# A change to a kernel

A Trainium2 kernel in Tile. Each change is traced through the code before it is run; then its result is given, and at the end why.

## The inputs

From the reference program:

~~~python
D_MODEL = 1024
BATCH = 1
SEQ = 1024
DEPTH = 1
ROPE_THETA = 10000.0
RMS_EPS = 1e-6
NEG_INF = -1e30
MLA_HEADS = 8
MLA_Q_RANK = 256
MLA_KV_RANK = 128
MLA_NOPE_DIM = 64
MLA_ROPE_DIM = 32
MLA_V_DIM = 64
MLA_QK_DIM = MLA_NOPE_DIM + MLA_ROPE_DIM
MLA_WIDTH = MLA_HEADS * MLA_V_DIM
Q_BLOCK = 128
DIL_CONFIGS = ((128, 1), (512, 4), (2048, 16))
DIL_GROUPS = len(DIL_CONFIGS)
DIL_HEADS_PER_GROUP = 8
DIL_HEAD_DIM = 64
DIL_HEADS = DIL_GROUPS * DIL_HEADS_PER_GROUP
DIL_QKV_WIDTH = DIL_HEADS * DIL_HEAD_DIM
DIL_WIDTH = DIL_HEADS_PER_GROUP * DIL_HEAD_DIM
IN_SPLITS = (MLA_Q_RANK, MLA_KV_RANK, MLA_ROPE_DIM, MLA_WIDTH,
             DIL_QKV_WIDTH, DIL_QKV_WIDTH, DIL_QKV_WIDTH, DIL_WIDTH,
             D_MODEL, D_MODEL)
IN_WIDTH = sum(IN_SPLITS)
kernel_name = "hybrid_mla_dilated_gated_encoder"
_drawn_inputs = setup_inputs
def setup_inputs(seed: int = 0) -> dict:
    key = jax.random.key(seed)
    ks = jax.random.split(key, 14)
    f32 = jnp.float32
    def normal(k, shape, fan_in):
        return jax.random.normal(k, shape, f32) * fan_in ** -0.5
    def gain(k, shape):
        return 1.0 + 0.02 * jax.random.normal(k, shape, f32)
    x = jax.random.normal(ks[0], (BATCH, SEQ, D_MODEL), f32)
    positions = jnp.broadcast_to(jnp.arange(SEQ, dtype=jnp.int32)[None, :], (BATCH, SEQ))
    return {
        "x": x,
        "positions": positions,
        "attn_norm_g": gain(ks[1], (DEPTH, D_MODEL)),
        "w_in": normal(ks[2], (DEPTH, D_MODEL, IN_WIDTH), D_MODEL),
        "b_gate": 0.02 * jax.random.normal(ks[3], (DEPTH, 2 * D_MODEL), f32),
        "mla_q_norm_g": gain(ks[4], (DEPTH, MLA_Q_RANK)),
        "mla_kv_norm_g": gain(ks[5], (DEPTH, MLA_KV_RANK)),
        "w_uq": normal(ks[6], (DEPTH, MLA_Q_RANK, MLA_HEADS * MLA_QK_DIM), MLA_Q_RANK),
        "w_ukv": normal(ks[7], (DEPTH, MLA_KV_RANK, MLA_HEADS * (MLA_NOPE_DIM + MLA_V_DIM)), MLA_KV_RANK),
        "w_o_mla": normal(ks[8], (DEPTH, MLA_WIDTH, D_MODEL), MLA_WIDTH),
        "w_o_dil": normal(ks[9], (DEPTH, DIL_WIDTH, D_MODEL), DIL_WIDTH),
        "w_out": normal(ks[10], (DEPTH, D_MODEL, D_MODEL), D_MODEL),
        "final_norm_g": gain(ks[11], (D_MODEL,)),
    }
def setup_inputs(seed=0):
    import zlib
    import numpy as np
    out = dict(_drawn_inputs(seed))
    spreads = {}
    factors = {'attn_norm_g': 8.0,
     'b_gate': 21.74,
     'mla_q_norm_g': 8.0,
     'mla_kv_norm_g': 8.0,
     'final_norm_g': 8.012}
    for name, (base, spread) in spreads.items():
        noise = np.random.default_rng([zlib.crc32(name.encode()), seed]).standard_normal(out[name].shape)
        drawn = base * np.exp(spread * noise) if base else spread * noise
        out[name] = __import__('jax').numpy.asarray(drawn.astype(out[name].dtype))
    for name, factor in factors.items():
        out[name] = (out[name] * factor).astype(out[name].dtype)
    return out
~~~

## The kernel

This version passes the check below. Parts that the changes do not touch are left out, as marked.

~~~python
from contextlib import ExitStack
import numpy as np
import concourse.bacc as bacc
import concourse.bass as bass
import concourse.tile as tile
from concourse import mybir
from concourse.bass_utils import run_bass_kernel_spmd
F32 = mybir.dt.float32
F32R = mybir.dt.float32r
I32 = mybir.dt.int32
AF = mybir.ActivationFunctionType
ALU = mybir.AluOpType
AX = mybir.AxisListType
PSUM = bass.MemoryType.PSUM
DRAM = bass.MemoryType.DRAM
S = 1024
D = 1024
EPS = 1e-6
NEG = -8e30
MAGIC = 12582912.0
INV_2PI = 0.15915493667125702
C_2PI = (6.28125, 0.0019350051879882812, 3.019915981956753e-07, 2.5579538487363607e-12)
# ... lines 23 to 35 stand in the diff
            next(gen)
        except StopIteration as e:
            return e.value
class Net:
# ... lines 40 to 48 left out
    def dma(self, out, in_):
        out, in_ = (x.bitcast(F32) if x.dtype == F32R else x for x in (out, in_))
        self.nc.sync.dma_start(out=out, in_=in_)
    def mm3(self, out, lh, ll, rh, rl, start, stop, skip=False):
        mm = self.nc.tensor.matmul
        mm(out, lh, rh, start=start, stop=False, skip_group_check=skip)
        mm(out, lh, rl, start=False, stop=False, skip_group_check=skip)
        return mm(out, ll, rh, start=False, stop=stop, skip_group_check=skip)
    def split(self, raw, h, l, sub):
        self.nc.scalar.copy(out=h, in_=raw)
        sub.tensor_tensor(out=l, in0=raw, in1=h.bitcast(F32), op=ALU.subtract)
    def wtile(self, src, wp=None, n=8, bufs=4):
        raw = self.wp.tile([128, 8, 128], F32, name="w_raw")
        wp = wp or self.wp
# ... lines 63 to 71 left out
    def at(self, w, i):
        return tuple(x[:, i % 4] for x in w[i // 4])
    def proj_steps(self, w, half, pool):
        ps = pool.tile([128, 512], F32, name="pj")
        t = slice(half * 512, half * 512 + 512)
        for kc in range(8):
# ... lines 78 to 88 left out
        self.ident, self.ga, self.gq, self.hb, self.iv = c[:, 0:128], c[:, 128:136], c[:, 136:139], c[:, 139:155], c[:64, 155:156]
# ... lines 90 to 96 left out
        for _ in range(3):
# ... lines 98 to 117 left out
    def latent_proj(self, lp, wl, xp, pj):
# ... lines 119 to 125 left out
        for half in range(2):
            ps = [pj.tile([128, 512], F32, name="pj") for _ in range(4)]
            todo = []
            for kc in range(8):
                self.load_x(half, kc, xp)
                if half == 0:
                    raw = wl.tile([128, 416], F32, name="wl_raw", bufs=3)
# ... lines 133 to 159 left out
        pt = pp.tile([128, 512], F32, name="pj")
# ... lines 161 to 191 left out
    def rope(self, pa, pb, cos, sin, tp):
        nc = self.nc
        v = nc.vector
        m = [tp.tile([128, 512], F32, name=f"rope_m{i}") for i in range(4)]
        for mi, (p, tab) in zip(m, ((pa, cos), (pb, sin), (pb, cos), (pa, sin))):
            v.tensor_tensor(out=mi, in0=p, in1=tab, op=ALU.mult)
        nc.gpsimd.tensor_tensor(out=m[0], in0=m[0], in1=m[1], op=ALU.subtract)
        nc.gpsimd.tensor_tensor(out=m[2], in0=m[2], in1=m[3], op=ALU.add)
        return m[0], m[2]
    def up_weights(self, lp):
# ... lines 202 to 206 left out
        for i in range(3):
            raw = lp.tile([128, 1024], F32, name="u_raw")
# ... lines 209 to 212 left out
    def latents(self, up, lp, tp, pj):
# ... lines 214 to 216 left out
        for half in range(2):
            c512 = slice(half * 512, half * 512 + 512)
# ... lines 219 to 234 left out
                pt = pj.tile([128, 512], F32, name="pj")
# ... lines 236 to 241 left out
            cos, sin = self.cos_m[:, c512], self.sin_m[:, c512]
# ... lines 243 to 255 left out
                ps = pj.tile([128, 512], F32, name="pj")
# ... lines 257 to 264 left out
            pa, pb = up_q(slice(512, 640)), up_q(slice(640, 768))
# ... lines 266 to 271 left out
                ps = pj.tile([128, 512], F32, name="pj")
# ... lines 273 to 277 left out
            for t in range(4):
                ps = pj.tile([128, 512], F32, name="pj")
# ... lines 280 to 284 left out
                r0 = half * 512 + t * 128
                self.dma(self.mv[r0:r0 + 128], st.rearrange("p h a d -> p (h a d)"))
    def dil_v(self, g, quad, tp, pj):
        nc, a = self.nc, self.a
        w = []
        for kk in range(2):
            raw = self.wp.tile([128, 4, 256], F32, name="w_raw")
            self.dma(raw, a["wv"][g * 2 + quad, kk])
            for k in range(0, 4, 2):
                wp = (self.wp, self.wpx)[kk]
# ... lines 295 to 298 left out
        for t in range(8):
            ps = pj.tile([128, 512], F32, name="pj")[:, :256]
            for kc in range(8):
                wh, wl = w[kc // 2]
                sl = slice(128 * t, 128 * t + 128)
# ... lines 304 to 306 left out
            if g < 2:
# ... lines 308 to 311 left out
                if g == 0:
                    dst = self.dv[0][128 * t + 64:128 * t + 192, x]
                else:
                    dst = self.dv[1].rearrange("(r m) x -> m r x", r=4)[32 * t:32 * t + 32, :, x]
                self.dma(dst, st.rearrange("p h a d -> p (h a d)"))
            else:
                st = tp.tile([128, 4, 64], F32, name="dv_s2")
                nc.scalar.mul(st, pv, f)
                self.dma(self.dv[2][128 * t:128 * t + 128, quad * 256:quad * 256 + 256], st.rearrange("p h d -> p (h d)"))
    def block_sums(self, sp, tp):
        nc, a = self.nc, self.a
        p = nc.gpsimd
        self.sh = [sp.tile([128, 4, 512], F32R, name=f"s{i}_h") for i in range(4)]
        self.sl = [sp.tile([128, 4, 512], F32R, name=f"s{i}_l") for i in range(4)]
        for kc in range(4):
            y = {}
            for i in range(2):
                for k in range(2):
                    x = y[i, k] = tp.tile([128, 512], F32, name=f"y{i}{k}", bufs=2)
                    c = kc + 4 * k
                    self.dma(x, a["xt"][i, :, c])
                    nc.scalar.mul(x, x, self.ga[:, c:c + 1])
            p.tensor_tensor(out=y[1, 1], in0=y[1, 0], in1=y[1, 1], op=ALU.add)
            p.tensor_tensor(out=y[1, 0], in0=y[0, 0], in1=y[1, 0], op=ALU.subtract)
            p.tensor_tensor(out=y[0, 0], in0=y[1, 1], in1=y[0, 0], op=ALU.subtract)
# ... lines 337 to 449 stand in the diff
        self.dma(z, self.zs[zj][:, c])
        self.nc.vector.tensor_tensor(out=x, in0=x, in1=z, op=ALU.mult)
        self.split(x, br[0][:, j, c], br[1][:, j, c], self.nc.gpsimd)
# ... lines 453 to 466 stand in the diff
                    yield
            while todo:
                while not self.dil_done:
                    yield
# ... lines 471 to 477 stand in the diff
        bp = right("brm", self.brm_pool)
        self.brm = [bp.tile([128, 4, S], F32R, name=f"brm_{c}") for c in "hl"]
        x_tile = lambda: self.ot.tile([128, 512], F32, name="br_x")
        t_tile = lambda: self.ot.tile([128, 512], F32, name="gate")
        todo = [(j, half) for j in range(3) for half in range(2)]
        for dt in range(8):
            if dt % 2 == 0:
                w = self.wtile(a["wod"][dt // 2])
            for half in range(2):
                c = slice(512 * half, 512 * half + 512)
                t, ps = yield from self.o_proj(1, dt, half, w, dt % 2 * 4, range(4), self.brd, t_tile(), pj)
                m1[dt, half] = self.m1_pool.tile([128, 512], F32, name=f"m1_{dt}{half}")
                nc.vector.scalar_tensor_tensor(out=m1[dt, half], in0=t, scalar=1.0, in1=ps, op0=ALU.add, op1=ALU.mult)
                if todo and todo[0][0] < self.mla_done:
                    j, h2 = todo.pop(0)
                    self.piece(self.ma, j, h2, j, self.brm, x_tile(), t_tile())
                yield
        while todo:
            while todo[0][0] >= self.mla_done:
# ... lines 497 to 511 left out
    def o_proj(self, i, dt, half, w, w0, js, br, t, pp, w3=None):
        c = slice(512 * half, 512 * half + 512)
        ps = pp.tile([128, 512], F32, name="pj")
        self.dma(t, self.gt[8 * i + dt][:, c])
        for j in js:
            wh, wl = self.at(w3, dt) if j == 3 and w3 else self.at(w, w0 + j)
# ... lines 518 to 521 left out
    def mla_attention(self, ap, pp):
        nc = self.nc
        v = nc.vector
        for pair in range(4):
# ... lines 526 to 528 left out
            for hh in range(2):
# ... lines 530 to 539 left out
                for u in range(4):
# ... lines 541 to 558 left out
                    for cp in range(4):
                        pt = pp.tile([128, 512], F32, name="pt", bufs=NB_PT)
                        for c2 in range(2):
                            for b2 in range(2):
                                kc = cp * 2 + c2
# ... lines 564 to 567 left out
                        pl = ap.tile([128, 512], F32R, name="pt_l", bufs=2)
                        self.split(pt, ph, pl, v)
                        for c2 in range(2):
                            kc = cp * 2 + c2
# ... lines 572 to 588 left out
        tp = pp.tile([128, 512], F32, name="pt", bufs=NB_PT)
        nc.tensor.transpose(tp[:8, :128], d.rearrange("p h b -> p (h b)"), self.ident)
        ds = ap.tile([128, 512], F32, name="av_t", bufs=2)[:8, :128]
        nc.scalar.copy(out=ds, in_=tp[:8, :128])
        self.dma(self.mr[pair, half].rearrange("h (b t) -> (h b) t", t=128), ds)
        r = ap.tile([128, 512], F32, name="bc", bufs=NB_BC)
        for hh in range(2):
# ... lines 596 to 610 left out
    def av_sum(self, av, out, ap, view=None):
        nc = self.nc
        t = ap.tile([128, 512], F32, name="av_t", bufs=2)[:64]
        nc.scalar.copy(out=t, in_=av[64:128])
# ... lines 615 to 617 left out
        nc.vector.tensor_tensor(out=out, in0=i0, in1=i1, op=ALU.add)
    def soft_block(self, s, mask, p, st, g, hh, b):
        nc = self.nc
        nm, den = st[:, g, 0, hh, b:b + 1], st[:, g, 1, hh, b:b + 1]
        nc.vector.tensor_tensor_reduce(out=p, in0=s, in1=mask, op0=ALU.add, op1=ALU.min, scale=-0.125, scalar=3e38, accum_out=nm)
        nc.scalar.activation(out=p, in_=p, func=AF.Exp, scale=-1.0, bias=nm, accum_out=den)
    def dil_head(self, g, h, hh, st, num, ap, pp):
        nc = self.nc
        mm = nc.tensor.matmul
        out = slice(64 * hh, 64 * hh + 64)
        pad = 128 if g == 0 else 0
        nch = 9 if g == 0 else 8
# ... lines 630 to 638 stand in the diff
            p = ap.tile([128, 512], F32, name="p", bufs=3)
            for i in range(2):
                b = u * 2 + i
                o = slice(256 * i, 256 * i + 256)
                qs = slice(128 * b, 128 * b + 128)
                ks = slice(128 * b, 128 * b + 256) if g == 0 else slice(256 * u, 256 * u + 256)
# ... lines 645 to 647 left out
                self.soft_block(s[:, o], mask, p[:, o], st, g, hh, b)
            self.feed(FEED[2 * g])
            pt = pp.tile([128, 512], F32, name="pt", bufs=NB_PT)
            order = ((0, 0), (1, 0), (0, 1), (1, 1)) if g == 0 else ((0, 0), (0, 1), (1, 0), (1, 1))
            for n, (c, i) in enumerate(order):
                self.anchor = nc.tensor.transpose(pt[:, 128 * n:128 * n + 128], p[:, 256 * i + 128 * c:256 * i + 128 * c + 128], self.ident)
            self.feed(FEED[2 * g + 1])
            if u % 2 == 0:
                av = pp.tile([128, 512], F32, name="av", bufs=NB_AV)
# ... lines 657 to 665 left out
            else:
# ... lines 667 to 670 left out
                for c in range(2):
                    for n, x in enumerate((th, tl)):
# ... lines 673 to 679 left out
    def dil_classes(self, pair, st, num, ap, pp):
# ... lines 681 to 685 left out
        qz = []
        for hh in range(2):
            h = 2 * pair + hh
            q = self.op.tile([128, 8, 2, 64], F32, name="op_b", bufs=2)
# ... lines 690 to 697 stand in the diff
            self.dma(vz[r, :, hh], self.dv[2].rearrange("(j u) x -> j u x", u=16)[:, :, c])
        nm, den = (st[:, 2, i].rearrange("p h b -> p b h") for i in range(2))
        P = []
        for u in range(2):
            s = self.sp.tile([128, 512], F32, name="s_ps", bufs=NB_S)
            s4 = s.rearrange("p (b h m) -> p b h m", b=4, h=2)
            for i in range(4):
                for hh in range(2):
                    self.anchor = mm(s4[:, i, hh], qz[hh][:, 4 * u + i].rearrange("p e m -> p (e m)"), k[:, hh, 4 * u + i], start=True, stop=True)
            b4 = slice(4 * u, 4 * u + 4)
# ... lines 708 to 710 left out
            v.tensor_tensor(out=p4, in0=s4, in1=nm[:, b4].unsqueeze(3).to_broadcast([128, 4, 2, 64]), op=ALU.add)
            nc.scalar.activation(out=p, in_=p, func=AF.Exp, scale=0.125)
            v.tensor_reduce(out=den[:, b4], in_=p4, axis=AX.X, op=ALU.add)
            self.feed(FEED[4])
            P.append(p)
        for u, p in enumerate(P):
# ... lines 717 to 746 left out
    def combine(self, pair, st, nums, ap, dx, pp):
        nc = self.nc
        v = nc.vector
        tp = pp.tile([128, 512], F32, name="pt", bufs=NB_PT)
        nc.tensor.transpose(tp[:96, :128], st.rearrange("p g a h b -> p (g a h b)"), self.ident)
        ts = ap.tile([128, 512], F32, name="av_t", bufs=2)[:96, :128]
        nc.scalar.copy(out=ts, in_=tp[:96, :128])
        self.dma(self.sd[pair].rearrange("g a h (b t) -> (g a h b) t", t=128), ts)
        sn = dx.tile([16, 3, 4, 64], F32, name="c_sn", bufs=1)
        for g in range(3):
            n = DIL[g]
            src = self.sd[pair, g].rearrange("a h t -> (a h t)")
# ... lines 759 to 779 left out
        v.tensor_tensor(out=dd[:, 0], in0=dd[:, 0], in1=dd[:, 1], op=ALU.add)
        v.tensor_tensor(out=dd[:, 0], in0=dd[:, 0], in1=dd[:, 2], op=ALU.add)
# ... lines 782 to 786 left out
        for half in range(2):
            c = slice(512 * half, 512 * half + 512)
# ... lines 789 to 792 left out
                v.tensor_tensor(out=nums[g][:, c], in0=nums[g][:, c], in1=r, op=ALU.mult)
            for g in (1, 2):
                nc.gpsimd.tensor_tensor(out=nums[0][:, c], in0=nums[0][:, c], in1=nums[g][:, c], op=ALU.add)
        self.dma(self.da[pair], nums[0])
# ... lines 797 to 803 stand in the diff
            mh = {}
            ml = mp.tile([128, 8, S], F32R, name="mg_l")
            early = lambda half, dt: (half, dt) in self.early
            pairs = sorted({dt // 2 for half in range(2) for dt in range(8) if not early(half, dt)})
            order = [(half, 2 * p + i) for p in pairs[:-2] for half in range(2) for i in range(2) if not early(half, 2 * p + i)]
            for half in range(2):
                left = [dt for dt in range(8) if (half, dt) not in order]
                a1, a2 = ([dt for dt in left if early(half, dt) == e] for e in (False, True))
                order += [(half, x) for _, x in sorted([((i + .5) / len(y), x) for y in (a1, a2) for i, x in enumerate(y)])]
            done = [[dt for h, dt in order if h == half] for half in range(2)]
            w = {}
            loads = [(kc, slice(512 * ch, 512 * ch + 512)) for ch in range(2) for kc in range(8)]
            for half, dt in order:
                c = slice(512 * half, 512 * half + 512)
                t = mp.tile([128, 512], F32, name="gate", bufs=5)
                if not early(half, dt):
                    if dt // 2 not in w:
                        w[dt // 2] = self.wtile(a["wom"][dt // 2], n=6)
                    t, ps = run_all(self.o_proj(0, dt, half, w[dt // 2], dt % 2 * 3, range(4), self.brm, t, pp, w3))
                else:
                    t, ps = run_all(self.o_proj(0, dt, half, None, 0, [3], self.brm, t, pp, w3))
                v.scalar_tensor_tensor(out=t, in0=t, scalar=1.0, in1=ps, op0=ALU.add, op1=ALU.mult)
                nc.gpsimd.tensor_tensor(out=t, in0=t, in1=self.m1[dt, half], op=ALU.add)
                mh[dt, half] = self.m1_pool.tile([128, 512], F32R, name=f"m1_{dt}{half}")
                self.split(t, mh[dt, half], ml[:, dt, c], v)
                kc, cs = loads.pop(0)
                raw = mp.tile([128, 512], F32, name="wo_raw", bufs=3)
# ... lines 831 to 837 stand in the diff
                for t in range(8):
                    ts = slice(128 * t, 128 * t + 128)
                    x = tp.tile([128, D], F32, name="x_res")
# ... lines 841 to 844 left out
                    for i, (lo, hi) in enumerate(zip(cuts, cuts[1:])):
                        cs = slice(lo, hi)
                        ps = pp.tile([128, 512], F32, name="pj")[:, :hi - lo]
                        for n, kc in enumerate(done[t // 4]):
                            self.mm3(ps, mh[kc, t // 4][:, 128 * (t % 4):128 * (t % 4) + 128], ml[:, kc, ts], oh[:, kc, cs], ol[:, kc, cs], n == 0, n == 7)
                        v.scalar_tensor_tensor(out=x[:, cs], in0=ps, scalar=0.5, in1=x[:, cs], op0=ALU.mult, op1=ALU.add)
                        nc.scalar.activation(out=y[:, cs], in_=x[:, cs], func=AF.Square, accum_out=ss[:, i:i + 1])
                        nc.gpsimd.tensor_tensor(out=x[:, cs], in0=x[:, cs], in1=gf[:, cs], op=ALU.mult)
                        if i == 0:
                            v.tensor_scalar(out=ss[:, 0:1], in0=ss[:, 0:1], scalar1=0.5 / D, scalar2=0.5 * EPS, op0=ALU.mult, op1=ALU.add)
                        else:
                            v.scalar_tensor_tensor(out=ss[:, i:i + 1], in0=ss[:, i:i + 1], scalar=0.5 / D, in1=ss[:, i - 1:i], op0=ALU.mult, op1=ALU.add)
# ... lines 857 to 861 left out
    def run(self):
        tc, nc = self.tc, self.nc
        with ExitStack() as ctx:
            dp = ctx.enter_context(tc.tile_pool(name="dram", bufs=1, space=DRAM))
            dt = lambda name, shape, d=F32: dp.tile(list(shape), d, name=name)
# ... lines 867 to 908 stand in the diff
                        self.dil_v(g, quad, vp, pj)
                    for x in (self.cos_d, self.sin_d):
                        for half in range(2):
                            c = slice(512 * half, 512 * half + 512)
                            nc.gpsimd.tensor_tensor(out=x[:, c], in0=x[:, c], in1=self.R[:, c], op=ALU.mult)
                    z = vp.tile([128, 8, 64], F32, name="zero", bufs=1)
# ... lines 915 to 939 stand in the diff
                    self.mask1 = m[:, 768:1280].rearrange("p (a b) -> p a b", b=256)
                    self.pt0 = [dx.tile([128, 19 * 128], F32R, name=f"pt0_{c}") for c in "hl"]
# ... lines 942 to 948 stand in the diff
                    self.stop = True
# ... lines 950 to 956 stand in the diff
    f = np.ascontiguousarray
    w = np.asarray(inputs["w_in"])[0].reshape(8, 128, 8096)
    ar = np.arange
    def cols(c):
        return f(w[:, :, c].transpose(1, 0, 2))
    tiles = [416 + 128 * i + ar(128) for i in range(4)]
    tiles += [5536 + 128 * i + ar(128) for i in range(4)]
    tiles += [6048 + 128 * i + ar(128) for i in range(16)]
    for g in range(3):
        for quad in range(2):
            for base in (928, 2464):
                for c in range(2):
                    tiles.append(np.concatenate([base + (g * 8 + quad * 4 + j) * 64 + c * 32 + ar(32) for j in range(4)]))
    wv = np.stack([cols(4000 + i * 256 + ar(256)).reshape(128, 2, 4, 256).transpose(1, 0, 2, 3) for i in range(6)])
    uq = np.asarray(inputs["w_uq"])[0].reshape(2, 128, 8, 96).transpose(1, 0, 2, 3)
    uq = np.concatenate([uq[..., s].reshape(128, 2, -1) for s in (slice(0, 64), slice(64, 80), slice(80, 96))], axis=2)
    ukv = np.asarray(inputs["w_ukv"])[0].reshape(128, 8, 2, 64).transpose(0, 2, 1, 3).reshape(128, 1024)
    wo = [np.asarray(inputs[n])[0].reshape(4, 128, 4, 2, 128).transpose(2, 1, 3, 0, 4) for n in ("w_o_mla", "w_o_dil")]
# ... lines 975 to 992 left out
        "wt": np.stack([cols(t) for t in tiles]),
# ... lines 994 to 1016 left out
~~~

## The check

Each version is built for the chip and then run in the instruction-level simulator with its race detector on. The run must end, and the outputs must be finite and agree with the reference within bounds. A version can fail by a data race, a semaphore race, a deadlock, NaN or inf, wrong values, a read of memory that it has not written, or a refusal by the build. The simulator fills memory that was never written with NaN and refuses most reads of bytes that still belong to an earlier tile. Tile gives a tile its slot at its first write; tiles of one tag take their slots in the order in which the code first writes them, while other ready work may be reordered; a deadlock over slots is found when the kernel is built. The race detector takes semaphore waits and drains, with what follows from them, as order. Queue order serves between TensorE's matmuls and transposes, except in the row-tile case below; on another engine it does not order a compute instruction's write after an earlier compute instruction's read, whatever the distance. It also counts as data races, when nothing orders them, two engines on one PSUM bank and 32-partition quadrant, reads included; two matmuls from different row tiles of one tiling mode into one bank and quadrant; and two Pool instructions in which different Q7 cores both read or both write the same 16 partitions, the cores being counted from each operand's start partition. A wait on an engine's compute instruction covers its earlier compute instructions. Most reads of SBUF or PSUM bytes last written under another tensor's name are refused, padding included.

## Change 1, to the kernel above

~~~diff
--- before.py
+++ after.py
@@ -23,13 +23,13 @@
 PI_LO = 3.1415925
 QK_SCALE = float(np.float32(96.0 ** -0.5))
 FIRST_FEED = 19
-FEED = (1.9, 1.35, 1.2, 1.25, 2, 3, 0.7, 0.7)
+FEED = (1.9, 1.35, 1.2, 1.25, 2, 3, 1.1, 1.1)
 NB_BC = 4
 NB_A = 6
 NB_S, NB_PT, NB_PJ, NB_AV = 4, 2, 1, 1
 DIL = (1, 4, 16)
 T_ZM, T_QK = 0, 24
-ZG_PAIRS = ((8, 2), (10, 5), (12, 8), (14, 11))
+LEAD = 5
 def run_all(gen):
     while True:
         try:
@@ -337,113 +337,156 @@
             p.tensor_tensor(out=y[0, 1], in0=y[0, 1], in1=y[0, 0], op=ALU.subtract)
             for i, x in enumerate((y[1, 1], y[0, 0], y[1, 0], y[0, 1])):
                 self.split(x, self.sh[i][:, kc], self.sl[i][:, kc], nc.vector)
-    def block_pair(self, first, tp, pp):
-        nc, a = self.nc, self.a
-        p, v = nc.gpsimd, nc.vector
-        self.pairs += 1
-        raw = []
+    def block_loads(self, n, item):
+        raw = [self.raw_pools[n % 2].tile([128, 8, 128], F32, name="w_raw", bufs=2) for _ in range(2)]
         for i in range(2):
-            raw.append(self.wp.tile([128, 8, 128], F32, name="w_raw") if self.pairs % 3 == 0 else tp.tile([128, 8, 128], F32, name="w_raw", bufs=4))
-            self.dma(raw[i], a["wt"][first + i])
-        b = {(k, i): raw[i][:, 4 * k:4 * k + 4] for k in range(2) for i in range(2)}
-        hx = lambda i, k: tuple(x[:, 4 * k:4 * k + 4, 512 * i:512 * i + 512] for x in (self.hTh, self.hTl))
-        sx = lambda i: (self.sh[i], self.sl[i])
-        ps = {n: pp.tile([128, 512], F32, name=f"st_{n}") for n in "abcd"}
-        def operand(x):
-            wp = (self.wp, self.wpx)[self.turn % 2]
-            self.turn += 1
+            self.dma(raw[i], self.a["wt"][item[0] + i])
+        self.blk[n] = {(k, i): raw[i][:, 4 * k:4 * k + 4] for k in range(2) for i in range(2)}
+    def block_minus(self, j, items):
+        n, k = divmod(j, 7)
+        if n < len(items) and k in (2, 3, 4, 6):
+            b = self.blk[n]
+            out, x, y = {2: ((0, 0), (0, 1), (0, 0)), 3: ((0, 1), (1, 1), (0, 1)), 4: ((0, 0), (1, 1), (0, 0)), 6: ((1, 0), (1, 0), (0, 0))}[k]
+            self.nc.gpsimd.tensor_tensor(out=b[out], in0=b[x], in1=b[y], op=ALU.subtract)
+    def block_operand(self, j, items):
+        n, k = divmod(j, 7)
+        if n < len(items):
+            wp = (self.wp, self.wpx)[j % 2]
             h = wp.tile([128, 4, 128], F32R, name="w_h", bufs=4)
             l = wp.tile([128, 4, 128], F32R, name="w_l", bufs=4)
-            self.split(x, h, l, p)
-            return h, l
-        def product(bank, w, act, start, stop=False):
-            for kc in range(4):
-                self.mm3(ps[bank], w[0][:, kc], w[1][:, kc], act[0][:, kc], act[1][:, kc], start and kc == 0, stop and kc == 3, skip=True)
-        def minus(out, x, y):
-            p.tensor_tensor(out=b[out], in0=x, in1=b[y], op=ALU.subtract)
-        def copied(bank):
-            x = tp.tile([128, 512], F32, name="st_c", bufs=2)
-            nc.scalar.copy(out=x, in_=ps[bank])
-            return x
-        b11, b21, t1, t3, t2, b22, t4 = (0, 0), (1, 0), (0, 0), (0, 1), (0, 0), (1, 1), (1, 0)
-        w1, w2 = operand(b[b11]), operand(b[b21])
-        minus(t1, b[0, 1], b11)
-        minus(t3, b[b22], (0, 1))
-        product("a", w1, hx(0, 0), True)
-        product("b", w2, hx(0, 1), True, True)
-        w1, w2 = operand(b[t1]), operand(b[t3])
-        minus(t2, b[b22], t1)
-        product("c", w1, sx(0), True)
-        u = copied("a")
-        v.tensor_tensor(out=ps["b"], in0=ps["b"], in1=u, op=ALU.add)
-        product("d", w2, sx(2), True)
-        w1, w2 = operand(b[b22]), operand(b[t2])
-        minus(t4, b[b21], t2)
-        u = copied("c")
-        t = tp.tile([128, 512], F32, name="st_t")
-        v.tensor_tensor(out=t, in0=ps["d"], in1=u, op=ALU.add)
-        product("a", w2, sx(1), False, True)
-        product("c", w1, sx(3), False, True)
-        product("d", operand(b[t4]), hx(1, 1), False, True)
-        u = copied("a")
-        for bank, x in (("a", t), ("c", u), ("d", u)):
-            v.tensor_tensor(out=ps[bank], in0=ps[bank], in1=x, op=ALU.add)
-        return {(0, 0): ps["b"], (1, 0): ps["c"], (0, 1): ps["d"], (1, 1): ps["a"]}
-    def zg_pair(self, first, tp, pp):
-        nc = self.nc
-        out = self.block_pair(T_ZM + first, tp, pp)
-        st = [tp.tile([128, S], F32, name=f"dq_st{c}0") for c in range(2)]
-        for half in range(2):
+            self.split(self.blk[n][((0, 0), (1, 0), (0, 0), (0, 1), (0, 0), (1, 1), (1, 0))[k]], h, l, self.nc.gpsimd)
+            self.opd[j] = h, l
+    def block_product(self, j, ps):
+        k = j % 7
+        hx = lambda i, c: tuple(x[:, 4 * c:4 * c + 4, 512 * i:512 * i + 512] for x in (self.hTh, self.hTl))
+        act = (lambda: hx(0, 0), lambda: hx(0, 1), lambda: self.s[0], lambda: self.s[2], lambda: self.s[1], lambda: self.s[3], lambda: hx(1, 1))[k]()
+        w = self.opd.pop(j)
+        out = ps["abcdacd"[k]]
+        for kc in range(4):
+            self.mm3(out, w[0][:, kc], w[1][:, kc], act[0][:, kc], act[1][:, kc], k < 4 and kc == 0, k in (1, 4, 5, 6) and kc == 3, skip=True)
+    def block_steps(self, n, item, ps, tp):
+        nc = self.nc
+        v, act = nc.vector, nc.scalar
+        a, b, c, d = (ps[x] for x in "abcd")
+        tmp = {}
+        def copied(i, x):
+            tmp[i] = tp.tile([128, 512], F32, name="st_c", bufs=2)
+            act.copy(out=tmp[i], in_=x)
+        def both():
+            tmp["t"] = tp.tile([128, 512], F32, name="st_t")
+            v.tensor_tensor(out=tmp["t"], in0=d, in1=tmp[1], op=ALU.add)
+        add = lambda x, i: v.tensor_tensor(out=x, in0=x, in1=tmp[i], op=ALU.add)
+        steps = {
+            2: [lambda: copied(0, a)],
+            3: [lambda: add(b, 0)],
+            4: [lambda: copied(1, c)],
+            5: [both],
+            6: [lambda: copied(2, a), lambda: add(a, "t")],
+            7: [lambda: add(c, 2)],
+            9: [lambda: add(d, 2)],
+        }
+        _, g, quad, which = item
+        parts = 2 if g < 2 else 1
+        dst = (self.dq if which == 0 else self.dk)[g][quad]
+        off = 64 if (g == 0 and which) else 0
+        st = {}
+        def tiles(half):
             for i in range(2):
-                z = tp.tile([128, 512], F32, name=f"rope_m{i}")
-                self.zg_out(first + i, half, out[i, half], z, st[i][:, 512 * half:512 * half + 512])
-    def zg_out(self, i, half, ps, z, t):
-        nc = self.nc
-        c = slice(512 * half, 512 * half + 512)
-        nc.vector.tensor_tensor(out=z, in0=ps, in1=self.R[:, c], op=ALU.mult)
-        if i < 8:
-            nc.scalar.activation(out=t, in_=z, func=AF.Tanh, scale=0.5)
-            nc.gpsimd.tensor_tensor(out=t, in0=t, in1=z, op=ALU.mult)
-            nc.gpsimd.tensor_tensor(out=t, in0=t, in1=z, op=ALU.add)
-            self.dma(self.zs[i][:, c], t)
-        else:
-            nc.scalar.activation(out=t, in_=z, func=AF.Tanh, scale=0.5, bias=self.hb[:, i - 8:i - 7])
-            self.dma(self.gt[i - 8][:, c], t)
-    def dil_qk(self, g, quad, which, tp, pp):
-        nc, a = self.nc, self.a
-        v = nc.vector
-        parts = 2 if g < 2 else 1
-        st = [[tp.tile([128, S], F32R if g < 2 else F32, name=f"dq_st{c}{p}") for p in range(parts)] for c in range(2)]
-        out = self.block_pair(T_QK + (g * 2 + quad) * 4 + which * 2, tp, pp)
-        for half in range(2):
+                if g < 2:
+                    st[i, half] = tp.tile([128, 2, 512], F32R, name=f"dq_st{i}{half}")
+                else:
+                    st[i, half] = st[i, 0] if half else tp.tile([128, S], F32, name=f"dq_st{i}0")
+        def rope(half, pa, pb):
             c512 = slice(half * 512, half * 512 + 512)
-            pa, pb = o = out[0, half], out[1, half]
             cos, sin = self.cos_d[:, c512], self.sin_d[:, c512]
-            m = [tp.tile([128, 512], F32, name=f"rope_m{i}") for i in range(2)]
-            for x, y in zip(m, (pb, pa)):
-                v.tensor_tensor(out=x, in0=y, in1=sin, op=ALU.mult)
-            for x in o:
-                v.tensor_tensor(out=x, in0=x, in1=cos, op=ALU.mult)
-            for x, y, op in zip(o, m, (ALU.subtract, ALU.add)):
-                v.tensor_tensor(out=x, in0=x, in1=y, op=op)
-            for c in range(2):
+            m = []
+            def sines():
+                for i, x in enumerate((pb, pa)):
+                    m.append(tp.tile([128, 512], F32, name=f"rope_m{i}"))
+                    v.tensor_tensor(out=m[i], in0=x, in1=sin, op=ALU.mult)
+            def cosines():
+                for x in (pa, pb):
+                    v.tensor_tensor(out=x, in0=x, in1=cos, op=ALU.mult)
+            def sums():
+                v.tensor_tensor(out=pa, in0=pa, in1=m[0], op=ALU.subtract)
+                v.tensor_tensor(out=pb, in0=pb, in1=m[1], op=ALU.add)
+            return sines, cosines, sums
+        def views(half, i, x):
+            if g == 0:
+                return x, [st[i, half][:, p] for p in range(2)]
+            if g == 1:
+                return x.rearrange("p (m r) -> p r m", r=4), [st[i, half][:, p].rearrange("p (r m) -> p r m", r=4) for p in range(2)]
+            return x.rearrange("p (m b e) -> p e b m", b=8, e=2), [st[i, half].rearrange("p (e b m) -> p e b m", e=2, b=8)[:, :, :, 32 * half:32 * half + 32]]
+        def high(half, o):
+            tiles(half)
+            for i in range(2):
+                x, y = views(half, i, o[i])
+                for e in ((slice(None),) if g < 2 else (0, 1)):
+                    ix = (slice(None), e) if g == 2 else slice(None)
+                    act.copy(out=y[0][ix], in_=x[ix])
+        def low(half, o):
+            if g < 2:
+                for i in range(2):
+                    x, y = views(half, i, o[i])
+                    v.tensor_tensor(out=y[1], in0=x, in1=y[0].bitcast(F32), op=ALU.subtract)
+        def store(half):
+            if g == 2:
+                if half:
+                    for i in range(2):
+                        self.dma(dst[i, :, 0], st[i, 0])
+                return
+            for i in range(2):
                 if g == 0:
-                    src, dst = o[c], [x[:, c512] for x in st[c]]
-                elif g == 1:
-                    src = o[c].rearrange("p (m r) -> p r m", r=4)
-                    dst = [x.rearrange("p (r m) -> p r m", r=4)[:, :, 128 * half:128 * half + 128] for x in st[c]]
+                    self.dma(dst[i, :, :, off + 512 * half:off + 512 * half + 512], st[i, half])
                 else:
-                    src = o[c].rearrange("p (m b e) -> p e b m", b=8, e=2)
-                    dst = st[c][0].rearrange("p (e b m) -> p e b m", e=2, b=8)[:, :, :, 32 * half:32 * half + 32]
-                    for e in range(2):
-                        nc.scalar.copy(out=dst[:, e], in_=src[:, e])
-                    continue
-                self.split(src, dst[0], dst[1], v)
-        off = 64 if (g == 0 and which) else 0
-        dst = (self.dq if which == 0 else self.dk)[g]
-        for c in range(2):
-            for p in range(parts):
-                self.dma(dst[quad * 4:quad * 4 + 4, p, c, :, off:off + S], st[c][p])
+                    for p in range(2):
+                        self.dma(dst[i, :, p].rearrange("x (r m) -> x r m", r=4)[:, :, 128 * half:128 * half + 128], st[i, half][:, p].rearrange("p (r m) -> p r m", r=4))
+        put = lambda k, f: steps.setdefault(k, []).append(f)
+        r0, r1 = rope(0, b, c), rope(1, d, a)
+        put(7, r0[0])
+        put(8, r0[1])
+        put(8, r0[2])
+        put(9, r1[0])
+        put(10, lambda: high(0, (b, c)))
+        put(10, r1[1])
+        put(11, r1[2])
+        put(11, lambda: low(0, (b, c)))
+        put(12, lambda: high(1, (d, a)))
+        put(12, lambda: store(0))
+        put(12, lambda: low(1, (d, a)))
+        put(13, lambda: store(1))
+        return steps
+    def blocks(self, items, tp, pp):
+        self.blk, self.opd = {}, {}
+        self.raw_pools = (self.wp, tp)
+        self.s = [(h, l) for h, l in zip(self.sh, self.sl)]
+        places = 7 * len(items)
+        steps, ps = {}, {}
+        for n in range(2):
+            self.block_loads(n, items[n])
+        for j in range(LEAD):
+            self.block_minus(j, items)
+            self.block_operand(j, items)
+        self.block_minus(LEAD, items)
+        with self.tc.manual_schedule():
+            for x in range(1, places + 14):
+                n, k = divmod(x - 1, 7)
+                j = x - 1
+                if j < places:
+                    if k == 0:
+                        ps[n] = {c: pp.tile([128, 512], F32, name=f"st_{c}{n % 2}") for c in "abcd"}
+                        steps[n] = self.block_steps(n, items[n], ps[n], tp)
+                    self.block_product(j, ps[n])
+                todo = []
+                for m, y in ((n, k + 1), (n - 1, k + 8)):
+                    if m in steps:
+                        todo += steps[m].pop(y, [])
+                for f in todo:
+                    f()
+                self.block_operand(j + LEAD, items)
+                self.block_minus(j + LEAD + 1, items)
+                if k == 2 and n + 2 < len(items):
+                    self.block_loads(n + 2, items[n + 2])
     def piece(self, src, j, half, zj, br, x, z):
         c = slice(half * 512, half * 512 + 512)
         self.dma(x, src[j][:, c])
@@ -453,14 +496,24 @@
     def fillers(self, pj):
         nc, tc, a = self.nc, self.tc, self.a
         todo = [(j, half) for j in range(4) for half in range(2)]
-        with tc.tile_pool(name="zt", bufs=2, side="right") as tp:
+        with tc.tile_pool(name="zt", reuse_waits="tile", bufs=2, side="right") as tp:
             z_tile = lambda: tp.tile([128, 512], F32, name="zg_z")
             t_tile = lambda: tp.tile([128, 512], F32, name="zg_t")
-            for i in [4, 5, 6, 7, 0, 1, 2, 3, *range(16, 24)]:
+            for i in [4, 5, 6, 7, 0, 1, 2, 3, *range(16, 24), *range(8, 16)]:
                 w = self.wtile(a["wt"][T_ZM + i])
                 for half in range(2):
+                    c = slice(half * 512, half * 512 + 512)
                     ps = yield from self.proj_steps(w, half, pj)
-                    self.zg_out(i, half, ps, z_tile(), t_tile())
+                    z, t = z_tile(), t_tile()
+                    nc.vector.tensor_tensor(out=z, in0=ps, in1=self.R[:, c], op=ALU.mult)
+                    if i < 8:
+                        nc.scalar.activation(out=t, in_=z, func=AF.Tanh, scale=0.5)
+                        nc.gpsimd.tensor_tensor(out=t, in0=t, in1=z, op=ALU.mult)
+                        nc.gpsimd.tensor_tensor(out=t, in0=t, in1=z, op=ALU.add)
+                        self.dma(self.zs[i][:, c], t)
+                    else:
+                        nc.scalar.activation(out=t, in_=z, func=AF.Tanh, scale=0.5, bias=self.hb[:, i - 8:i - 7])
+                        self.dma(self.gt[i - 8][:, c], t)
                     if self.dil_done and todo:
                         j, h2 = todo.pop(0)
                         self.piece(self.da, j, h2, 4 + j, self.brd, z_tile(), t_tile())
@@ -471,7 +524,7 @@
                 j, h2 = todo.pop(0)
                 self.piece(self.da, j, h2, 4 + j, self.brd, z_tile(), t_tile())
         self.ht_pool.close()
-        right = lambda name, stack, bufs=1: stack.enter_context(tc.tile_pool(name=name, bufs=bufs, side="right"))
+        right = lambda name, stack, bufs=1: stack.enter_context(tc.tile_pool(name=name, reuse_waits="tile", bufs=bufs, side="right"))
         self.m1_pool = right("m1", self.end_pools)
         m1 = self.m1 = {}
         self.ot = right("ot", self.end_pools, 2)
@@ -630,9 +683,11 @@
         q = self.op.tile([128, 2, S], F32R, name="op_b", bufs=2)
         k = self.op.tile([128, S + 128], F32R, name="op_a", bufs=2)
         vv = self.op.tile([128, 9, 128], F32R, name="op_c", bufs=2)
+        hr = slice(32 * (h % 4), 32 * (h % 4) + 32)
         for rows in (slice(0, 64), slice(64, 128)):
-            self.dma(q[rows], self.dq[g][h].rearrange("p c r t -> (c r) p t"))
-        self.dma(k[:, :S + pad], self.dk[g][h].rearrange("a c r t -> (a c r) t"))
+            self.dma(q[rows], self.dq[g][h // 4][:, hr])
+        for p in range(2):
+            self.dma(k[64 * p:64 * p + 64, :S + pad], self.dk[g][h // 4][:, hr, p])
         self.dma(vv[:, :nch], self.dv[g].rearrange("(c p) x -> p c x", p=128)[:, :, 128 * h:128 * h + 128])
         for u in range(4):
             s = self.sp.tile([128, 512], F32, name="s_ps", bufs=NB_S)
@@ -690,8 +745,11 @@
             for e in range(2):
                 r, c = slice(64 * e, 64 * e + 64), slice(512 * e, 512 * e + 512)
                 nc.gpsimd.memset(q[r, :, 1 - e], 0.0)
-                self.dma(q[r, :, e], self.dq[2][h, 0].rearrange("c r t -> (c r) t")[:, c].rearrange("r (b m) -> r b m", b=8))
-                self.dma(k[r, hh], self.dk[2][h, 0].rearrange("c r t -> (c r) t")[:, c].rearrange("r (b m) -> r b m", b=8))
+                hr = slice(32 * (h % 4), 32 * (h % 4) + 32)
+                for i in range(2):
+                    ri = slice(64 * e + 32 * i, 64 * e + 32 * i + 32)
+                    self.dma(q[ri, :, e], self.dq[2][h // 4, i, hr, 0, c].rearrange("r (b m) -> r b m", b=8))
+                    self.dma(k[ri, hh], self.dk[2][h // 4, i, hr, 0, c].rearrange("r (b m) -> r b m", b=8))
             qz.append(q)
             r, c = slice(64 * hh, 64 * hh + 64), slice(128 * pair + 64 * hh, 128 * pair + 64 * hh + 64)
             nc.gpsimd.memset(vz[r, :, 1 - hh], 0.0)
@@ -797,7 +855,7 @@
     def output(self, pp):
         nc, a, tc = self.nc, self.a, self.tc
         v = nc.vector
-        with tc.tile_pool(name="w3", bufs=1) as w3p, tc.tile_pool(name="wo", bufs=1) as wp, tc.tile_pool(name="mg", bufs=1) as mp:
+        with tc.tile_pool(name="w3", reuse_waits="tile", bufs=1) as w3p, tc.tile_pool(name="wo", reuse_waits="tile", bufs=1) as wp, tc.tile_pool(name="mg", reuse_waits="tile", bufs=1) as mp:
             w3 = self.wtile(a["wom3"], wp=w3p, bufs=2)
             oh = wp.tile([128, 8, D], F32R, name="wout_h")
             ol = wp.tile([128, 8, D], F32R, name="wout_l")
@@ -831,7 +889,7 @@
                 self.dma(raw, a["w_out"][128 * kc:128 * kc + 128, cs])
                 self.split(raw, oh[:, kc, cs], ol[:, kc, cs], v)
             self.brm_pool.close()
-            with tc.tile_pool(name="fin", bufs=2) as tp:
+            with tc.tile_pool(name="fin", reuse_waits="tile", bufs=2) as tp:
                 gf = tp.tile([128, D], F32, name="g_fin", bufs=1)
                 self.dma(gf, a["g_final"].partition_broadcast(128))
                 nc.gpsimd.tensor_scalar(out=gf, in0=gf, scalar1=-1.0, scalar2=None, op0=ALU.mult)
@@ -867,42 +925,41 @@
             self.qn, self.kn = dt("s_qn", (512, 2, S), F32R), dt("s_kn", (512, 2, S), F32R)
             self.qr, self.kp = dt("s_qr", (2, 128, 2, S), F32R), dt("s_kp", (32, 2, S), F32R)
             self.mv = dt("s_mv", (S, 1024), F32R)
-            self.dq = [dt(f"s_dq{g}", (8, 2 if g < 2 else 1, 2, 32, S), F32R if g < 2 else F32) for g in range(3)]
-            self.dk = [dt(f"s_dk{g}", (8, 2 if g < 2 else 1, 2, 32, S + (128 if g == 0 else 0)), F32R if g < 2 else F32) for g in range(3)]
+            self.dq = [dt(f"s_dq{g}", (2, 2, 128, 2 if g < 2 else 1, S), F32R if g < 2 else F32) for g in range(3)]
+            self.dk = [dt(f"s_dk{g}", (2, 2, 128, 2 if g < 2 else 1, S + (128 if g == 0 else 0)), F32R if g < 2 else F32) for g in range(3)]
             self.dv = [dt("s_dv0", (S + 128, 1024), F32R), dt("s_dv1", (S, 1024), F32R), dt("s_dv2", (S, 512))]
             self.zs, self.gt = dt("s_zs", (8, 128, S)), dt("s_gt", (16, 128, S))
             self.ma, self.da = dt("s_ma", (4, 128, S)), dt("s_da", (4, 128, S))
             self.mr, self.sd, self.rr = dt("s_mr", (4, 2, 2, 512)), dt("s_sd", (4, 3, 2, 2, S)), dt("s_rr", (4, 6, S))
-            cp = ctx.enter_context(tc.tile_pool(name="const", bufs=1))
+            cp = ctx.enter_context(tc.tile_pool(name="const", reuse_waits="tile", bufs=1))
             self.constants(cp)
             self.rs, self.cst = dt("s_rs", (8, 128)), dt("s_cs", (64, 2, S))
             self.rcol = cp.tile([128, 8], F32, name="rcol")
             self.ht_pool = ExitStack()
             self.end_pools = ExitStack()
             self.brm_pool = ExitStack()
-            self.wp = ctx.enter_context(tc.tile_pool(name="wp", bufs=2, side="right"))
-            hp = self.ht_pool.enter_context(tc.tile_pool(name="ht", bufs=1, side="right"))
+            self.wp = ctx.enter_context(tc.tile_pool(name="wp", reuse_waits="tile", bufs=2, side="right"))
+            hp = self.ht_pool.enter_context(tc.tile_pool(name="ht", reuse_waits="tile", bufs=1, side="right"))
             self.R = hp.tile([128, S], F32, name="R")
             self.hTh = hp.tile([128, 8, S], F32R, name="hT_h")
             self.hTl = hp.tile([128, 8, S], F32R, name="hT_l")
-            self.turn = self.pairs = 0
-            with tc.tile_pool(name="wpx", bufs=2, side="right") as self.wpx, tc.tile_pool(name="cosd", bufs=1, side="right") as dpool, ExitStack() as sums:
-                with tc.tile_pool(name="pj_a", bufs=NB_A, space=PSUM) as pj, tc.tile_pool(name="dvp", bufs=3, side="right") as vp:
-                    with tc.tile_pool(name="lp", bufs=1) as lp, tc.tile_pool(name="pj_l", bufs=8 - NB_A, space=PSUM) as pl:
-                        with tc.tile_pool(name="wl", bufs=1) as wl, tc.tile_pool(name="xp", bufs=3) as xp:
+            with tc.tile_pool(name="wpx", reuse_waits="tile", bufs=2, side="right") as self.wpx, tc.tile_pool(name="cosd", reuse_waits="tile", bufs=1, side="right") as dpool, ExitStack() as sums:
+                with tc.tile_pool(name="pj_a", reuse_waits="tile", bufs=NB_A, space=PSUM) as pj, tc.tile_pool(name="dvp", reuse_waits="tile", bufs=3, side="right") as vp:
+                    with tc.tile_pool(name="lp", reuse_waits="tile", bufs=1) as lp, tc.tile_pool(name="pj_l", reuse_waits="tile", bufs=8 - NB_A, space=PSUM) as pl:
+                        with tc.tile_pool(name="wl", reuse_waits="tile", bufs=1) as wl, tc.tile_pool(name="xp", reuse_waits="tile", bufs=3) as xp:
                             self.latent_proj(lp, wl, xp, pj)
                             self.tables(xp)
                             self.token_factors(xp, pl)
-                        with tc.tile_pool(name="cosm", bufs=1) as mpool, tc.tile_pool(name="up", bufs=1) as lp:
+                        with tc.tile_pool(name="cosm", reuse_waits="tile", bufs=1) as mpool, tc.tile_pool(name="up", reuse_waits="tile", bufs=1) as lp:
                             self.cos_m, self.sin_m = self.table(mpool, "cs_m", 32)
                             self.cos_d, self.sin_d = self.table(dpool, "cs_d", 0)
                             up = self.up_weights(lp)
-                            with tc.tile_pool(name="lt", bufs=2) as tp:
+                            with tc.tile_pool(name="lt", reuse_waits="tile", bufs=2) as tp:
                                 self.latents(up, lp, tp, pl)
                             self.dil_v(0, 0, vp, pj)
                             self.dil_v(0, 1, vp, pj)
-                    sp = sums.enter_context(tc.tile_pool(name="sums", bufs=1))
-                    with tc.tile_pool(name="bs", bufs=1) as tp:
+                    sp = sums.enter_context(tc.tile_pool(name="sums", reuse_waits="tile", bufs=1))
+                    with tc.tile_pool(name="bs", reuse_waits="tile", bufs=1) as tp:
                         self.block_sums(sp, tp)
                         self.dil_v(1, 0, vp, pj)
                     for g, quad in ((1, 1), (2, 0), (2, 1)):
@@ -915,25 +972,19 @@
                     nc.gpsimd.memset(z, 0.0)
                     for r in (0, S + 64):
                         self.dma(self.dv[0][r:r + 64].rearrange("r (a b) -> (r a) b", b=512), z.rearrange("p a b -> p (a b)"))
-                        self.dma(self.dk[0][:, :, :, :, r:r + 64].rearrange("h a c r t -> (a c r) h t"), z)
-                with tc.tile_pool(name="dt", bufs=1, side="right") as tp, tc.tile_pool(name="st", bufs=2, space=PSUM) as pp:
-                    zg, n = list(ZG_PAIRS), 0
-                    for quad in range(2):
-                        for g in range(3):
-                            for which in range(2):
-                                self.dil_qk(g, quad, which, tp, pp)
-                                n += 1
-                                if zg and zg[0][1] == n:
-                                    self.zg_pair(zg.pop(0)[0], tp, pp)
+                        for p in range(2):
+                            self.dma(self.dk[0][:, :, :, p, r:r + 64].rearrange("q c x t -> x (q c) t"), z[:, 0:4])
+                with tc.tile_pool(name="dt", reuse_waits="tile", bufs=1, side="right") as tp, tc.tile_pool(name="st", reuse_waits="tile", bufs=1, space=PSUM) as pp:
+                    self.blocks([(T_QK + (g * 2 + quad) * 4 + which * 2, g, quad, which) for quad in range(2) for g in range(3) for which in range(2)], tp, pp)
             at = ExitStack()
-            pp = ctx.enter_context(tc.tile_pool(name="at", bufs=1, space=PSUM))
-            pj = at.enter_context(tc.tile_pool(name="pj_b", bufs=NB_PJ, space=PSUM))
+            pp = ctx.enter_context(tc.tile_pool(name="at", reuse_waits="tile", bufs=1, space=PSUM))
+            pj = at.enter_context(tc.tile_pool(name="pj_b", reuse_waits="tile", bufs=NB_PJ, space=PSUM))
             self.dil_done, self.mla_done, self.brm, self.early, self.stop = False, 0, None, [], False
             self.fill = self.fillers(pj)
             for _ in range(FIRST_FEED):
                 next(self.fill)
-            with tc.tile_pool(name="op", bufs=1) as self.op, tc.tile_pool(name="ap", bufs=1) as ap:
-                with tc.tile_pool(name="dx", bufs=1) as dx, tc.tile_pool(name="at_s", bufs=1, space=PSUM) as self.sp:
+            with tc.tile_pool(name="op", reuse_waits="tile", bufs=1) as self.op, tc.tile_pool(name="ap", reuse_waits="tile", bufs=1) as ap:
+                with tc.tile_pool(name="dx", reuse_waits="tile", bufs=1) as dx, tc.tile_pool(name="at_s", reuse_waits="tile", bufs=1, space=PSUM) as self.sp:
                     m = dx.tile([128, 1280], F32, name="masks")
                     self.dma(m, self.a["masks"])
                     self.mask0 = m[:, 0:768].rearrange("p (a b) -> p a b", b=256)
@@ -942,7 +993,7 @@
                     for x in self.pt0:
                         nc.gpsimd.memset(x.bitcast(F32).rearrange("p (s q) -> p s q", q=128)[:, 0:19:9], 0.0)
                     self.dil_attention(ap, dx, pp)
-                with tc.tile_pool(name="brd", bufs=1) as bp, tc.tile_pool(name="at_s2", bufs=2, space=PSUM) as self.sp2:
+                with tc.tile_pool(name="brd", reuse_waits="tile", bufs=1) as bp, tc.tile_pool(name="at_s2", reuse_waits="tile", bufs=2, space=PSUM) as self.sp2:
                     self.brd = [bp.tile([128, 4, S], F32R, name=f"brd_{c}") for c in "hl"]
                     self.dil_done = True
                     self.mla_attention(ap, pp)
@@ -950,7 +1001,7 @@
                     for _ in self.fill:
                         pass
             at.close()
-            with tc.tile_pool(name="yo", bufs=5, space=PSUM) as py:
+            with tc.tile_pool(name="yo", reuse_waits="tile", bufs=5, space=PSUM) as py:
                 self.output(py)
             self.end_pools.close()
 def _layout(inputs):
~~~

### Trace

1. The diff, hunk by hunk.
- Constants: `FEED[6:8]` change; `ZG_PAIRS` is replaced by `LEAD = 5`.
- `block_pair`, `zg_pair`, `zg_out`, `dil_qk` become `block_loads/minus/operand/product/steps` and `blocks` under `manual_schedule`. Tags `w_raw` (bufs=2, pools `wp` and `dt`), `w_h/w_l` (4 slots each in `wp`, `wpx`), PSUM `st_{a..d}{0,1}`, `st_c`, `st_t`, `rope_m`, `dq_st{i}{half}`.
- `fillers`: gate tiles 8..15 join the list, `zg_out` is inlined.
- `dil_head`, `dil_classes`: loads follow the new `dq/dk` layout (quad, i, 128, part, t).
- `output`, `run`: `reuse_waits="tile"` on all pools, new DRAM shapes, new zero padding of `dk[0]`, pool `st` at bufs=1.

2. Operand algebra. Issue order: minus(2) is issued after operand(1), since the prologue runs minus(j), operand(j) for j=0..4, then minus(5); in the loop operand(j+5) precedes minus(j+6). Sequence for one block: op0=B11, op1=B21, minus2 `(0,0)=B12-B11`=T1, op2=T1, minus3 `(0,1)=B22-B12`=T3, op3=T3, minus4 `(0,0)=B22-T1`=T2, op4=T2, op5=B22, minus6 `(1,0)=B21-T2`=T4, op6=T4. Products: a·hx(0,0), b·hx(0,1), c·s0, d·s2, a·s1 with T2, c·s3 with B22, d·hx(1,1) with T4. These pairings equal the removed `product` calls one for one.

3. Evacuation order inside a block. At x, product k=x-1 is issued, then step k+1.
- Step 2 copies a (P1) after product 1, before product 4 adds to a. Step 3: b=P2+P1.
- Step 4 copies c after product 2 and before product 5. Step 5 reads d (product 3 only) at x=5, product 6 comes at x=7.
- Step 6 at x=6: a holds P1+P6, `copied(2, a)`, then `add(a, "t")`. Step 7: `add(c, 2)`, then sines of (b, c) appended behind it. Step 9: `add(d, 2)`, then sines of (d, a).
- rope(0, b, c), rope(1, d, a) match the old map (0,0)=b, (1,0)=c, (0,1)=d, (1,1)=a.
- `start` is `k < 4 and kc == 0`; VectorE writes to a bank come only after its last product.

4. Do all steps get popped? Steps 1..7 through `(n, k + 1)`, 8..14 through `(n - 1, k + 8)`. places=84; block 11's step 13 falls at x=77+13=90, and x runs to 97. `block_loads(n + 2)` stops at n+2=11.

5. PSUM slots. Eight tags at bufs=1 fill 8 banks, as four tags at bufs=2 did. Block n+2 first writes a at x=7n+15, b at +16. Block n's last readers: `high(0)` step 10, `low(0)` step 11, `high(1)`/`low(1)` step 12. All are issued before x=7n+15, so each release precedes the new write.

6. `st_c`, 2 slots. Block 0: tmp0 slot A (step 2, read step 3), tmp1 slot B (step 4, read step 5), tmp2 slot A (step 6, read steps 7 and 9). At x=9 the todo order is block 1's step 2, then block 0's step 9: block 1's tmp0 needs a slot while tmp2 is still live, and slot B, freed at step 5, serves. Block 1's tmp1 at x=11 takes A, whose last reader `add(d, 2)` stands at x=9. Block 1's tmp2 at x=13 takes B, read at x=10. No write waits on a later-issued reader.

7. `rope_m`, `st_t`, `dq_st` at bufs=1. Sines of half 0 (x=7n+7) are read at step 8; half 1's sines at step 9, read at step 11; the next block's at 7n+14. `dq_st{i}0` is written at step 10, stored at step 12 (g<2) or 13 (g=2, where half 1 reuses `st[i, 0]`); the next block writes at 7n+17. Both shapes, [128,2,512] and [128,1024], are 4 KiB.

8. `w_h/w_l` slots. At x, operand j+5 is issued after product j; live operands are j+1..j+5, at most three per parity pool, against 4 slots. Operand j+5 reuses the slot of j-3, whose product is long issued.

9. `w_raw` slots. Loads for n+2 are issued at x=7n+3 into the pool of block n, whose two slots block n holds. Block n's last raw reader is operand(7n+6), issued where j+5=7n+6, j=7n+1, x=7n+2. That precedes the load by one trip. Is block n+2's data loaded before first use? operand(7n+14) is issued at j=7n+9, minus(7n+16) at j=7n+10; both are after x=7n+3, so `self.blk[n]` exists.

10. Engines and banks. ScalarE copies and VectorE ops share banks (step 6 on a, steps 10/11 on b, c). The Trainium skill, "PSUM — Partial Sum Buffer", states that two engines on one bank and quadrant collide, reads included, so order is needed: copy-then-add is a write after read, `low` depends on `high`'s output through `y[0]`, `high` depends on `sums`. At step 10, ScalarE reads b, c while VectorE works on d, a: different banks. At step 5, VectorE reads d and product 6 writes it later, a tracked write after read. Each VectorE op has one PSUM input; Pool touches only SBUF `w_raw`, `w_h`, `w_l`, all starting at partition 0. The bodies of `manual_schedule` and `reuse_waits` are not printed.

11. DRAM layout. Store g=0: `dst[i, :, :, off+512*half : ...]` is [128,2,512], like `st[i, half]`; with off=64 columns 64..1088 are covered. Padding: r=0 and r=1088, both parts p, `x (q c) t` gives [128,4,64]; q and c are adjacent dims, matching `z[:, 0:4]`. All 1152 columns are written. g=1: [128,4,128] into `(r m)` with m=256, at 128*half. g=2: `dst[i, :, 0]` is [128,1024], stored once both halves are in.

12. Loads. `dq[g][h//4][:, hr]` is (c=2, r=32, p=2, t=1024) into q[64 rows,2,S]; flattened, row=(c r), as before. k: (c, 32, t) into 64 rows per p, giving (a c r). The ranks of the two sides differ, while the element counts agree (131072 for q); the builder's handling is not printed. The SBUF side keeps partitions in dim 0. Weight columns put head j of a quad at rows 32j..32j+32, so `hr` selects the head. `dil_classes` fills rows 64e+32i from part i, columns `c`: all 128 rows of k and the e-slot of q.

13. Gates 8..15. They are now produced last in the filler's first loop, and read by `o_proj(0, ...)` through `gt[dt]`, later in the same generator or in `output`, after `for _ in self.fill` drains. The test on `self.stop` and the early path lie in lines left out; they follow the loop in the generator, so `gt[0..7]` is stored first. `ht_pool.close()` still follows the last use of `R`. Pool `dt` SBUF: `w_raw` falls from 4 to 2 slots, `dq_st` stays 16 KiB.

14. Weighing. The algebra, step order and every slot rotation close on printed lines. The riskiest new access is the reload of `w_raw` at x=7n+3, closed by `block_operand(j + LEAD, items)` having issued block n's last reader at x=7n+2; next are the rank-mismatched DMAs of step 12 and the shifted pool lifetimes from the longer filler. No fault is shown, so a pass is expected.

Verdict before the run: it passes the check (chance of passing: 70 in 100).

### Result

The version passed the check. It also gave the right result on a Trainium2 chip.

## Why change 1 passed

A near version deadlocked:

~~~text
DeadlockException: Deadlock detected!
Tile w_raw_2632 (needed by I-2634, InstDMACopy from kernel.py::51) is waiting for a slot of tag 'w_raw' (without tag= or offset=, a tile's tag is its name) of pool 'dt' (bufs=1); all of that tag's slots are held by w_raw_2631.
If the tiles on a line above must be live at the same time, raise bufs= for their tag or give some of them another tag.
  line 1066, in kernel: r = run_bass_kernel_spmd(program(arrays), [arrays], core_ids=[0])
  line 1061, in program: with tile.TileContext(nc, schedule_with_timeline_sim=True) as tc:
~~~

From that version to this one:

~~~diff
--- before.py
+++ after.py
@@ -339,5 +339,5 @@
                 self.split(x, self.sh[i][:, kc], self.sl[i][:, kc], nc.vector)
     def block_loads(self, n, item):
-        raw = [self.raw_pools[n % 2].tile([128, 8, 128], F32, name="w_raw") for _ in range(2)]
+        raw = [self.raw_pools[n % 2].tile([128, 8, 128], F32, name="w_raw", bufs=2) for _ in range(2)]
         for i in range(2):
             self.dma(raw[i], self.a["wt"][item[0] + i])
~~~

The tightest place is the slot count of tag `w_raw` in `block_loads`. Both tiles of a block are live together: `block_minus` computes `(0, 1)` minus `(0, 0)`, and `b[(0, 1)]` lies in `raw[1]` while `b[(0, 0)]` lies in `raw[0]`. The tag therefore needs two slots in each of `self.raw_pools = (self.wp, tp)`. Pool `wp` has `bufs=2`, but `tp` is pool `dt` with `bufs=1`, so odd blocks depend on the `bufs=2` in the `tile()` call.

The near version lacks that argument. Its message has `w_raw_2632`, wanted by the DMA I-2634, waiting in pool 'dt' (bufs=1) on the slot held by `w_raw_2631`. These are likely `raw[1]` and `raw[0]` of an odd block, likely block 1. The holder is released only after a subtraction that reads the waiting tile, which closes the cycle. The rule comes from the message: tiles of one tag that must be live together need as many slots. That build gave no program.

Two slots suffice because block n's last reader, operand 7n+6, is issued at x=7n+2 through `block_operand(j + LEAD, items)`, one trip before `if k == 2` loads block n+2. The removed `block_pair` was protected by `bufs=4` on the `dt` tag and by `wp`'s own two slots.

The trace in hindsight. One step overstated: step 1 puts `reuse_waits="tile"` on all pools, but the DRAM pool, `tc.tile_pool(name="dram", bufs=1, space=DRAM)`, is unchanged; the verdict did not rest on this. Step 9 decided it: each pool's two `w_raw` slots are held by block n, and its last reader at x=7n+2 precedes the reload at x=7n+3. The step took the two slots as given and did not state that in pool `dt` they come only from `bufs=2` in `block_loads`, the line the near version lacks. Step 10 rested on the unprinted `manual_schedule` and `reuse_waits`, step 12 on the builder's handling of DMAs whose sides differ in rank, and step 13 on left-out lines of `fillers` and an unformed space total. The pass settles these for the build and the simulator, and the chip run gave the right result.

To carry over. When a change moves an allocation into a pool chosen by index, count the tiles of that tag that one instruction reads together and compare with the slots the tag gets in each candidate pool, from the `tile()` call or else the pool's `bufs`.
